# A change to a kernel

A Trainium2 kernel in raw Bass. Each change is traced through the code before it is run; then its result is given, and at the end why.

## The inputs

From the reference program:

~~~python
D_MODEL = 1024
BATCH = 1
SEQ = 512
DEPTH = 1
N_BRANCH = 4
D_MIX = D_MODEL // N_BRANCH
HEAD_A = 64
H_A = D_MIX // HEAD_A
LORA_W = 32
LORA_A = 32
LORA_V = 32
LORA_G = 64
LNX_EPS = 64e-5
CHUNK = 128
GROUP_B = 64
G_B = D_MIX // GROUP_B
CONV_K = 3
GROUP_D = 16
G_D = D_MIX // GROUP_D
N_STATE = 64
D_FF = 4 * D_MODEL
EPS = 1e-6
LN_EPS = 1e-5
A_COLS = 3 * D_MIX + LORA_W + LORA_A + LORA_G
B_COLS = 2 * D_MIX
C_COLS = 3 * D_MIX
D_COLS = D_MIX
GATE_COLS = N_BRANCH * D_MODEL
OFF_B = A_COLS
OFF_C = OFF_B + B_COLS
OFF_D = OFF_C + C_COLS
OFF_G = OFF_D + D_COLS
N_IN = OFF_G + GATE_COLS
DEPTH_2 = 2
HEAD_DIM = 64
N_HEADS_TOTAL = D_MODEL // HEAD_DIM
N_MEM_HEADS = 4
N_MIX_HEADS = N_HEADS_TOTAL - N_MEM_HEADS
D_MIX_2 = N_MIX_HEADS * HEAD_DIM
D_MEMQ = N_MEM_HEADS * HEAD_DIM
MEM_TOKENS = 256
D_FF_2 = 2816
CONV_WIDTH = 3
ROPE_THETA = 10000.0
Q_BLOCK = 128
DILATED_BRANCHES = ((128, 1), (512, 4), (2048, 16))
N_MIXERS = 2
N_A_LAYERS = (DEPTH_2 + 1) // 2
def setup_inputs(seed=0):
    out = dict(first_inputs(seed))
    for name, value in second_inputs(seed + 1).items():
        if name != "x":
            out[name + "_2"] = value
    return out
def setup_inputs(seed=0):
    import zlib
    import numpy as np
    out = dict(_drawn_inputs(seed))
    spreads = {}
    factors = {'rwkv_w2': 8.0,
     'rwkv_a0': 8.0,
     'rwkv_kk': 2.952,
     'rwkv_ka': 2.771,
     'rwkv_lnx_w': 5.404,
     'rwkv_lnx_b': 8.0,
     'sg_ln_w': 5.601,
     'sg_ln_b': 8.0,
     'sg_bs': 3.898,
     's5_a_re': 64.0,
     's5_a_im': 64.0,
     's5_b_re': 64.0,
     's5_b_im': 64.0,
     's5_c_re': 64.0,
     's5_c_im': 64.0,
     's5_log_dt': 64.0,
     'norm_mem_2': 4.68,
     'conv_b_2': 2.759}
    for name, (base, spread) in spreads.items():
        noise = np.random.default_rng([zlib.crc32(name.encode()), seed]).standard_normal(out[name].shape)
        drawn = base * np.exp(spread * noise) if base else spread * noise
        out[name] = __import__('jax').numpy.asarray(drawn.astype(out[name].dtype))
    for name, factor in factors.items():
        out[name] = (out[name] * factor).astype(out[name].dtype)
    return out
~~~

## The kernel

This version passes the check below. Parts that the changes do not touch are left out, as marked.

~~~python
from contextlib import ExitStack
import numpy as np
import concourse.bass as bass
from concourse import mybir
from concourse.alu_op_type import AluOpType as ALU
F32 = mybir.dt.float32
F32R = mybir.dt.float32r
ACT = mybir.ActivationFunctionType
AX = mybir.AxisListType
P = 128
T = 512
D = 1024
KT = D // P
DM = 256
H_A, HD = 4, 64
C = 32
# ... lines 17 to 21 left out
NH, NMH = 12, 4
MT = 256
QB = T // P
S5T = 8
Q = 8
NQ = T // Q
SLOTS, BANKS, ADA = 4, 4, 4
# ... lines 29 to 43 left out
def vec_columns():
# ... lines 45 to 48 left out
    at, cols = 0, {}
    for name, n in sizes:
        cols[name] = (at, n)
        at += n
    return cols, at
VEC, NVEC = vec_columns()
def const_columns():
    sizes = [("ident", 128), ("ones", 128), ("hsum", 128), ("lt", 64), ("gt", 64), ("ge", 64),
             ("stack", 64), ("sum32", 32), ("hm", 2), ("rot", 128)]
    at, cols = 0, {}
    for name, n in sizes:
        cols[name] = (at, n)
        at += n
    return cols, at
# ... lines 63 to 67 left out
P_SETS = 3
# ... lines 69 to 74 left out
def build(nc, A, out):
# ... lines 76 to 81 left out
    with ExitStack() as ctx:
# ... lines 83 to 107 left out
        banks8 = ctx.enter_context(nc.psum_tensor("ps", [P, 8, T], F32))
        ps = [banks8[:, i, :] for i in range(8)]
        PA, PB, PC, PD = ps[4:]
# ... lines 111 to 113 left out
        u_dram = nc.dram_tensor("s5_u", (8, 16, 2, Q, NQ), F32, kind="Internal").ap()
        y_dram = nc.dram_tensor("s5_y", (Q, 16, 2, 8, NQ), F32, kind="Internal").ap()
# ... lines 116 to 144 left out
        rw_bd = place([("ab", (NCK, 64)), ("akT", (NCK, 64)), ("vt", (NCK, 64)), ("rbT", (NCK, 64)),
                       ("rkT", (NCK, 64)), ("tT", (NCK, 64)), ("kt", (NCK, P))], at=base_at)
# ... lines 147 to 157 left out
        sg_m["vt"] = sg_m["sq"].rearrange("p k (n c) -> p k n c", n=QB)
        assert sg_m["end"] <= sol_at
        s5_m = place([("e", (2, S5T, P)), ("toep", (16, Q, 16)), ("g", (2, S5T, P)), ("u_turned", (16, NQ)),
                      ("w", (4, T)), ("u", (2, Q, NQ))])
        assert s5_m["end"] == base_at
        s5_m.update(place([("f", (2, S5T, P)), ("tmp", (S5T, P)), ("bb", (2, S5T, 16)), ("b_in", (2, S5T, 16)),
                           ("c_in", (2, S5T, 16)), ("kern", (16, 16))], at=6144))
        assert s5_m["end"] == base_at
        s5_m.update(place([("ct", (S5T, NQ)), ("st", (S5T, NQ)), ("dec", (S5T, NQ)), ("pw", (2, S5T, Q + 1)), ("row", (S5T, NQ // 2))],
                          at=sol_at))
        s5_m["toep_in"] = arena[:, 6144:6144 + 16 * P].rearrange("p (j x) -> p j x", j=Q)
        s5_m["y_turned"], s5_m["y"], s5_m["sum"] = s5_m["u_turned"], s5_m["w"][:, 0:2], s5_m["w"][:, 2:4]
# ... lines 170 to 182 left out
        at_m = place([("q", (NP + NMP, T)), ("k", (NP, T)), ("km", (NMP, MT)), ("v", (QB, NH * HD)),
# ... lines 184 to 199 left out
        state = work[:, 2, 0:6 * HD].rearrange("p (a b c) -> p a b c", a=3, b=2)
        chain_y = work[:, 3, 0:2 * HD].rearrange("p (a b) -> p a b", a=2)
# ... lines 202 to 207 left out
        def _(sp):
# ... lines 209 to 237 left out
            for r in range(Q):
                for k in range(2):
                    sp.dma_start(s5_m["u_turned"][16 * r:16 * r + 16, 8 * k:8 * k + 8, :],
# ... lines 241 to 278 left out
            for layer in range(2):
# ... lines 280 to 284 left out
                else:
                    sp.wait_ge(S("forget_parts"), 1)
                    sp.wait_ge(S("tile"), n_fox_done)
                    for g in range(2):
                        for part in range(3):
                            sp.dma_start(h_lo[64 * g + part:64 * g + part + 1, 0:NP, :].bitcast(F32),
                                         work[g:NH:2, part, :]).then_inc(S("forget_in"), 16)
# ... lines 292 to 325 left out
        def _(dve):
# ... lines 327 to 330 left out
            def need(name, by=1):
                dve.wait_ge(S(name), n.next(name, by))
# ... lines 333 to 389 left out
                n.value["bank"] += tiles
# ... lines 391 to 403 left out
            def modulation(group, groups=1):
                need("ada_total", groups)
                cols = slice(8 * group, 8 * (group + groups))
                total = PD[:, 256:264] if group == 2 else PA[:, cols]
                do(dve.tensor_tensor(mod[:, cols], total, V("ada_b", 8 * group, 8 * groups), ALU.add))
# ... lines 409 to 414 left out
            def vector_recurrence():
                v, bd, sol = rw_in, rw_bd, rw_sol
# ... lines 417 to 456 left out
                pad = lambda name, k, g: rw_pad[name][64 * g:64 * g + 64, k, :, g, :]
                pc = small[:, 25:29, :].rearrange("p a b -> p (a b)").rearrange("p (k n) -> p k n", k=2)
                for k in range(2):
                    need("rw_exp")
                    for g in range(2):
                        do(dve.tensor_tensor(pad("r", k, g), half(v["r"][:, k], g), half(e[:, 0], g), ALU.mult))
# ... lines 463 to 465 left out
                    for g in range(2):
                        do(dve.scalar_tensor_tensor(pad("a", k, g), half(kk[:, k], g), -1.0, half(e[:, 1], g), ALU.mult, ALU.mult))
                    need("rw_exp")
                    for g in range(2):
                        do(dve.tensor_tensor(pad("b", k, g), half(v["a"][:, k], g), half(e[:, 0], g), ALU.mult))
                        do(dve.tensor_tensor(pad("k", k, g), half(v["k"][:, k], g), half(e[:, 0], g), ALU.mult), "rw_padded")
                def bd_copy(dst, mask=None, per=8, name=None):
                    for q in range(NCK // per):
                        need("bd")
                        i = n.value["bd"] - 1
# ... lines 476 to 482 left out
                bd_copy(bd["ab"], K("lt"))
                do(dve.memset(small[:, 39, :], 0.0), "ab_scores")
                bd_copy(bd["akT"], K("gt"))
                bd_copy(bd["rkT"], K("ge"))
                bd_copy(bd["rbT"], K("ge"))
                do(dve.memset(bd["tT"], 0.0), "tT_clear")
                bd_copy(bd["kt"], per=4)
                for k in range(2):
                    for g in range(2):
                        do(dve.tensor_copy(pad("k", k, g), half(v["v"][:, k], g)), "v_padded")
                bd_copy(bd["vt"])
# ... lines 494 to 518 left out
                do(dve.memset(state, 0.0), "state_set")
                for c in range(NCK):
                    now, then = c % 2, 1 - c % 2
                    for p in range(2):
                        do(dve.tensor_scalar(state[:, 2, p, :], state[:, now, p, :], pc[:, p, c:c + 1], None, ALU.mult))
                    need("rec_y", 2)
                    do(dve.tensor_copy(chain_y[0:64, 0, :], ps[4][0:64, 0:HD]), "rec_y_copied")
                    step_beside()
                    need("rec_sa", 2)
                    do(dve.tensor_copy(chain_y[0:64, 1, :], ps[6][0:64, 0:HD]), "rec_sa_copied")
                    step_beside()
                    for p in range(2):
# ... lines 531 to 533 left out
                        do(dve.scalar_tensor_tensor(state[:, then, p, :], ps[4 + p][:, P:P + HD], pc[:, p, c:c + 1], state[:, 2, p, :],
                                                    ALU.mult, ALU.add), "state_set")
# ... lines 536 to 540 left out
                o, sq = sol["o"], bd["ab"]
                mean, var = small[:, 29:31, :].rearrange("p a b -> p (a b)"), small[:, 31:33, :].rearrange("p a b -> p (a b)")
                spread = lambda s: s.unsqueeze(2).broadcast_to((P, NCK, HD))
                do(dve.tensor_reduce(mean, o, AX.X, ALU.add))
                do(dve.tensor_scalar(mean, mean, 1.0 / HD, None, ALU.mult))
# ... lines 546 to 548 left out
                do(dve.tensor_scalar(var, var, 1.0 / HD, LNX_EPS, ALU.mult, ALU.add), "rw_var")
# ... lines 550 to 553 left out
                over = lambda at: vec[:, at:at + HD].unsqueeze(1).broadcast_to((P, NCK, HD))
# ... lines 555 to 565 left out
            def vector_layer(layer):
# ... lines 567 to 594 left out
                for name, dst in (("q", q), ("k", kk)):
                    for i in range(NP):
                        if layer == 0:
                            do(dve.scalar_tensor_tensor(dst[:, i, :], tile()[:], HD ** -0.5 if name == "q" else 1.0, rstd,
# ... lines 599 to 617 left out
                if layer == 0:
# ... lines 619 to 629 left out
                    part = lambda i: work[0:NH, i, :].bitcast(F32R)
                    do(dve.tensor_copy(part(0), f(4)))
                    do(dve.tensor_tensor(f(3), f(4), f(0), ALU.subtract))
                    do(dve.tensor_copy(part(1), f(3)))
                    do(dve.tensor_tensor(part(2), f(3), f(1), ALU.subtract), "forget_parts")
                for i in range(NMP):
                    do(dve.scalar_tensor_tensor(q[:, NP + i, :], tile()[:], HD ** -0.5, rstd, ALU.mult, ALU.mult), "dve_freed")
# ... lines 637 to 712 left out
            for part in TWO_PI:
                do(dve.scalar_tensor_tensor(th, kq, -part, th, ALU.mult, ALU.add))
# ... lines 715 to 748 left out
            wide = lambda v: v.unsqueeze(2).broadcast_to((P, S5T, 16))
# ... lines 750 to 755 left out
            for L in (1, 2, 4):
                last = [pw[:, part, :, L].unsqueeze(2).broadcast_to((P, S5T, L)) for part in range(2)]
                complex_product((pw[:, 0, :, L + 1:2 * L + 1], pw[:, 1, :, L + 1:2 * L + 1]), (pw[:, 0, :, 1:L + 1], pw[:, 1, :, 1:L + 1]), last,
                                tmp[:, :, 0:L])
            by_step = lambda part, first: pw[:, part, :, first:first + Q].unsqueeze(3).broadcast_to((P, S5T, Q, 16))
            by_channel = lambda v: v.unsqueeze(2).broadcast_to((P, S5T, Q, 16))
            blocks4 = lambda v: v.rearrange("p s (j c) -> p s j c", j=Q)
            f = [blocks4(m["f"][:, part]) for part in range(2)]
# ... lines 764 to 809 left out
            while L < NQ:
                over = lambda v: v.unsqueeze(2).broadcast_to((P, S5T, L))
# ... lines 812 to 817 left out
            do(dve.tensor_copy(dec, t1.unsqueeze(2).broadcast_to((P, S5T, NQ))))
# ... lines 819 to 872 left out
            for part in range(2):
                do(dve.tensor_tensor_scan(w[:, 2 + part, :], decay, w[:, part, :], 0.0, ALU.mult, ALU.add))
# ... lines 875 to 934 left out
        def _(act):
# ... lines 936 to 940 left out
            def need(name, by=1):
                act.wait_ge(S(name), n.next(name, by))
# ... lines 943 to 948 left out
                n.value["bank"] += tiles
# ... lines 950 to 1017 left out
            do(act.activation(s5_m["toep"].rearrange("p g j c -> p j g c"), s5_m["toep_in"].rearrange("p j (g c) -> p j g c", c=16), ACT.Copy), "s5_toep")
# ... lines 1019 to 1023 left out
            for k in range(2):
                need("sg_turned")
                do(act.activation(m["vt"][:, k].rearrange("p n c -> p (n c)"), ps[6 + k][:], ACT.Copy), "sg_vt")
            m = s5_m
            need("s5_outputs", 2)
            for g in range(2):
                do(act.activation(m["y_turned"].rearrange("p (s g) n -> p s g n", g=2)[:, :, g, :],
                                  ps[6 + g][:].rearrange("p (s n) -> p s n", n=NQ), ACT.Copy), "s5_out")
            count = [0, 0]
            def gate():
# ... lines 1034 to 1036 left out
                elif 12 <= p < 16:
                    act.wait_ge(S("bd"), 18)
                    act.wait_ge(S("gated"), 12)
                elif 16 <= p < 20:
                    act.wait_ge(S("bd"), 18)
# ... lines 1042 to 1103 left out
            def outputs(c):
                need("rec_o")
                for p in range(2):
                    rows = slice(64 * p, 64 * p + 64)
                    at = P + HD
                    do(act.activation(rw_sol["o"][rows, c, :], ps[6 + p][rows, at:at + HD], ACT.Copy), "rec_o_copied")
# ... lines 1110 to 1125 left out
            for c in range(NCK):
                need("rec_y", 2)
                do(act.activation(chain_y[64:128, 0, :], ps[5][64:128, 0:HD], ACT.Copy), "rec_y_copied1")
                step_beside()
                need("rec_sa", 2)
                do(act.activation(chain_y[64:128, 1, :], ps[7][64:128, 0:HD], ACT.Copy), "rec_sa_copied1")
# ... lines 1132 to 1153 left out
            for layer in range(2):
# ... lines 1155 to 1167 left out
                else:
                    for i in range(12):
# ... lines 1170 to 1172 left out
                        do(act.activation(rope_t[:, i % 2, :], bank[:], ACT.Copy, scale=HD ** -0.5 if i < 6 else 1.0), "rope_copied")
# ... lines 1174 to 1233 left out
        def _(pe):
# ... lines 1235 to 1238 left out
            def need(name, by=1):
                pe.wait_ge(S(name), n.next(name, by))
# ... lines 1241 to 1245 left out
            def product_steps(slot, blocks, hi, lo, owner, width=T, first_block=0, ready=None, first=True):
# ... lines 1247 to 1249 left out
                for k in range(blocks):
                    if ready is not None:
                        ready(k)
                    cols = slice(P * (first_block + k), P * (first_block + k) + P)
                    for i, (w, a) in enumerate(((w_hi, hi), (w_hi, lo), (w_lo, hi))):
                        mm = pe.matmul(bank, w[:, slot, cols], a(k), start=(k == 0 and i == 0), stop=(k == blocks - 1 and i == 2))
                        if first and k == 0 and i == 0 and piece[0] > 1:
                            mm.then_inc(S("w_used"), 1)
                    if k % 2 and k < blocks - 1:
                        yield
                mm.then_inc(S("tile"), 1)
# ... lines 1261 to 1275 left out
            def modulation(group):
# ... lines 1277 to 1279 left out
                for k in range(8):
                    mm = pe.matmul(total[:, k:k + 1], room["sum"][:, group % 2, P * k:P * k + P], K("ones")[:, 0:1],
                                   start=(group > 0), stop=True, skip_group_check=True)
                mm.then_inc(S("ada_total"), 1)
            def modulation_piece(q):
                pe.wait_ge(S(f"ada_in{q % ADA}"), 16 * (q // ADA + 1))
                for k in range(8):
                    mm = pe.matmul(PA[:, k:k + 1], ada_first["ada"][:, q % ADA, P * k:P * k + P],
                                   small[:, 0, q:q + 1], start=(q == 0 and k == 0), stop=False, skip_group_check=True)
                mm.then_inc(S("ada_taken"), 1)
# ... lines 1290 to 1298 left out
            def turn_values(i, width, layer):
# ... lines 1300 to 1307 left out
                for b in range(width // P):
                    mm = pe.transpose(ps[6 + i % 2][:, P * b:P * b + P], rope_t[:, i % 2, P * b:P * b + P], K("ident"))
                mm.then_inc(S("v_turned"), 1)
            def attention(layer):
# ... lines 1312 to 1316 left out
                def scores(u):
# ... lines 1318 to 1322 left out
                    half = lambda g: slice(64 * g, 64 * g + 64)
                    for g in range(2):
                        keys = at_m["k"][half(g), pair, 0:width] if pair < NP else at_m["km"][half(g), pair - NP, :]
                        mm = pe.matmul(bank(g)[:, 0:width], at_m["q"][half(g), pair, P * qb:P * qb + P], keys,
                                       start=True, stop=not fox)
                    if fox:
                        for g in range(2):
                            pe.matmul(bank(g)[:, 0:width], parts_r[half(g), :], h_lo[half(g), pair, 0:width], start=False, stop=False)
                        for g in range(2):
                            mm = pe.matmul(bank(g)[:, P * qb:P * qb + P], eye_r[:], causal_r[:], start=False, stop=True)
                    mm.then_inc(S("scores"), 1)
                def pair_output(pair):
# ... lines 1335 to 1338 left out
                    for b in range(blocks):
                        q0 = P * b if pair < NP else 0
                        for g in range(2):
                            at = HD * (2 * pair + g)
                            values = at_m["v"][:, b, at:at + HD] if pair < NP else at_m["vm"][:, b, at - HD * NH:at - HD * NH + HD]
                            mm = pe.matmul(ps[6 + pair % 2][64 * g:64 * g + 64, q0:T], values, pt[pair % 2][:, g, b, q0:T],
                                           start=(b == 0), stop=(b == blocks - 1))
                    mm.then_inc(S("head_out"), 1)
                if layer:
                    pe.wait_ge(S("mask_in"), 16)
                scores(0)
                scores(1)
                for u, (pair, qb, width, _) in enumerate(UNITS):
                    if u + 2 < len(UNITS):
                        scores(u + 2)
                    for g in range(2):
                        pe.wait_ge(S("probs"), 2 * (before + u) + g + 1)
                        if u:
                            pe.wait_ge(S("probs_kept"), 2 * (before + u - 1) + g + 1)
                        for b in range(width // P):
                            mm = pe.transpose(ps[4 + g][:, P * b:P * b + P], probs[u % P_SETS][:, g, P * b:P * b + P], K("ident"))
                        mm.then_inc(S("probs_turned"), 1)
                    if qb == 0 and pair:
                        pair_output(pair - 1)
                pair_output(NP + NMP - 1)
            pe.wait_ge(S("con_in"), 32)
            pe.wait_ge(S("c_act"), 1)
            for q in range(ADA_PE):
                modulation_piece(q)
            squares[0] += KT
            pe.wait_ge(S("square_used"), KT)
            pe.matmul(PB[:], K("ones"), work[:, 2, :], start=True, stop=True).then_inc(S("squares_total"), 1)
            m = s5_m
            halves = [slice(0, 64), slice(64, 128)]
            pe.wait_ge(S("s5_f"), 1)
            for i in range(4):
                for s in range(4):
                    mm = pe.transpose(ps[i][:, P * s:P * s + P], m["f"][:, i // 2, 4 * (i % 2) + s, :], K("ident"))
                mm.then_inc(S("s5_turned"), 1)
            for s in range(S5T):
                for part in range(2):
                    for g in range(2):
                        mm = pe.matmul(ps[6 + g][:, 16 * s:16 * s + 16], m["f"][halves[g], part, s, :], m["c_in"][halves[g], part, s, :],
                                       start=(part == 0), stop=(part == 1))
            mm.then_inc(S("s5_products"), 2)
            modulation(0)
            modulation(1)
            pe.wait_ge(S("s5_e"), 4)
            project(10, ["dve_freed"] * 6 + ["act_freed"] * 4, ready=h_tile)
            modulation(2)
            m = sg_m
            project(1, "s5_u")
            pe.wait_ge(S("act_freed"), 4)
            for k in range(2):
                mm = pe.matmul(PA[:], K("ones"), m["z"][:, 2 + k, :], start=(k == 0), stop=(k == 1))
            mm.then_inc(S("sg_sums"), 1)
            project(1, "s5_u")
            for k in range(2):
                need("sg_square")
                mm = pe.matmul(PB[:], K("ones"), m["sq"][:, k, :], start=(k == 0), stop=(k == 1))
            mm.then_inc(S("sg_sums"), 1)
            project(1, "dve_freed")
            for k in range(2):
                need("sg_normed")
                for b in range(QB):
                    mm = pe.transpose(ps[6 + k][:, P * b:P * b + P], m["z"][:, 2 + k, P * b:P * b + P], K("ident"))
                mm.then_inc(S("sg_turned"), 1)
            project(1, "dve_freed")
            need("sg_w_masked")
            for k in range(2):
                need("sg_vt")
                for g in range(2):
                    for b in range(QB):
                        mm = pe.matmul(ps[4 + k][64 * g:64 * g + 64, P * b:P * b + P], m["vt"][:, k, b, 64 * g:64 * g + 64],
                                       m["ws"][:, 2 * k + g, :], start=True, stop=True)
                mm.then_inc(S("sg_mixed"), 1)
            project(1, "dve_freed")
            m = s5_m
            pe.wait_ge(S("s5_u_in"), 32 * Q)
            pe.wait_ge(S("sg_y"), 2)
            for s in range(S5T):
                for part in range(2):
                    for g in range(2):
                        mm = pe.matmul(ps[4 + part][halves[g], NQ * s:NQ * s + NQ], m["e"][:, part, s, halves[g]], m["u_turned"][:, 2 * s + g, :],
                                       start=True, stop=True)
# ... lines 1424 to 1438 stand in the diff
                y = (lambda k: g_hi[:, 2 * b + k, :], lambda k: g_lo[:, 2 * b + k, :])
                for q in range(tiles // 4):
                    slot = open_piece()
                    for i in range(4):
                        product(slot, 2, *y, "gated", first_block=2 * i, first=(i == 0))
            v, bd = rw_in, rw_bd
            project(2, "gate")
            pe.wait_ge(S("lora_in"), 16)
            pe.wait_ge(S("rw_m"), 2)
            pe.wait_ge(S("s5_out"), 2)
            def adapted(rows, first_bank, after=None):
                for k in range(2):
                    if after is not None:
                        pe.wait_ge(S(after), k + 1)
                    pe.matmul(ps[first_bank + k][:], lora[rows, P * k:P * k + P], v["m"][rows, :],
                              start=True, stop=True).then_inc(S("rw_adapted"), 1)
            adapted(slice(0, 32), 4)
            adapted(slice(32, 64), 6)
            project(2, "gate")
            adapted(slice(64, 128), 4, "rw_decay")
            pe.wait_ge(S("conv_y"), 2)
            branch_out(0, 4)
            for k in range(2):
                need("rw_kk_square")
                pe.wait_ge(S("rw_g"), k + 1)
                pe.matmul(ps[4 + k][:], K("hsum"), v["e"][:, k], start=True, stop=True).then_inc(S("rw_head_sum"), 1)
            project(4, "gate")
            for k in range(2):
                need("rw_rk")
                pe.wait_ge(S("rw_a"), k + 1)
                pe.matmul(ps[6 + k][:], K("hsum"), v["e"][:, k], start=True, stop=True).then_inc(S("rw_head_sum"), 1)
            branch_out(0, 4)
            pe.wait_ge(S("rw_padded"), 4)
            banks = [0]
            def blocks(lhs, rhs, width, per):
                for q in range(NCK // per):
                    i = banks[0]
                    if i >= 4:
                        pe.wait_ge(S("bd_used"), i - 3)
                    banks[0] += 1
                    for c in range(per):
                        for p in range(2):
                            mm = pe.matmul(ps[4 + i % 4][64 * p:64 * p + 64, width * c:width * c + width], lhs(p, per * q + c),
                                           rhs(p, per * q + c), start=True, stop=True)
                    mm.then_inc(S("bd"), 1)
            pad = lambda name: (lambda p, c: rw_pad[name][:, p, c].rearrange("a h t -> a (h t)"))
            blocks(pad("a"), pad("b"), 64, 8)
            project(1, "gate")
            blocks(pad("k"), pad("a"), 64, 8)
            project(1, "gate")
            blocks(pad("k"), pad("r"), 64, 8)
            project(1, "gate")
            blocks(pad("b"), pad("r"), 64, 8)
            project(1, "gate")
            blocks(pad("k"), lambda p, c: K("ident"), P, 4)
            pe.wait_ge(S("v_padded"), 4)
            blocks(pad("k"), lambda p, c: K("stack"), 64, 8)
            blocks(pad("b"), lambda p, c: K("ident"), P, 4)
            branch_out(1, 4)
            project(4, "gate")
            project(4, "gate")
            def beside():
                y = lambda b: (lambda k: g_hi[:, 2 * b + k, :], lambda k: g_lo[:, 2 * b + k, :])
                slot = open_piece()
                for i in range(4):
                    yield from product_steps(slot, 2, *y(1), "gated", first_block=2 * i, first=(i == 0))
                for _ in range(4):
                    yield from product_steps(open_piece(), 8, *h, "gate")
                    slot = open_piece()
                    for i in range(4):
                        yield from product_steps(slot, 2, *y(2), "glu_gate" if i % 2 else "gated", first_block=2 * i, first=(i == 0))
                for _ in range(4):
                    yield from product_steps(open_piece(), 8, *h, "gate")
            steps = beside()
            pe.wait_ge(S("tT_in"), 16 * 8)
            pe.wait_ge(S("bd_used"), 18)
            pe.wait_ge(S("s5_y"), 2)
            rows = halves
            at_s, at_o = slice(P, P + HD), slice(P + HD, P + 2 * HD)
# ... lines 1518 to 1525 stand in the diff
                    need("rec_o_copied", 2)
                for p in range(2):
                    need("rec_y_copied1" if p else "rec_y_copied")
                    pe.matmul(ps[6 + p][rows[p], 0:HD], bd["tT"][rows[p], c, :], chain_y[rows[p], 0, :],
                              start=True, stop=True).then_inc(S("rec_sa"), 1)
# ... lines 1531 to 1542 stand in the diff
                pass
            project(4, "gate")
            pe.wait_ge(S("o_padded"), 2)
            opad = rw_pad["a"].rearrange("p a n h c -> p (a n h c)").rearrange("p (n x) -> p n x", n=NCK)
            for p in range(2):
                rows = slice(64 * p, 64 * p + 64)
                for c in range(NCK):
                    mm = pe.matmul(ps[4 + p][:, C * c:C * c + C], opad[rows, c, :], K("sum32")[rows, :], start=True, stop=True)
                mm.then_inc(S("rw_o"), 1)
            pe.wait_ge(S("rw_out"), 2)
            branch_out(3, 8)
            project(7, "x_done", ready=lambda k: need("merged"))
            modulation(3)
            project(1, "x_done")
            modulation(4)
            g = (of(g_hi), of(g_lo))
            hidden = lambda k: need("hidden")
            total_squares(work[:, 2, :])
            for group in range(FF_GROUPS):
                project(8, "hidden_relu", ready=h_tile if group == 0 else None)
                project(2, "x_done", operand=g, ready=hidden)
                if group == 0:
                    modulation(5)
                project(6, "x_done", operand=g)
            n.next("x_done", 8)
            for layer in range(2):
                if layer == 0:
                    project(1, "dve_freed", ready=h_tile)
                    total_squares(work[:, 2, :], count=2 * KT)
                    total_squares(work[:, 3, :], count=0, bank=PA)
                    project(9, "dve_freed")
                    total_squares(mem_total, MT)
                    project(2, "dve_freed")
                else:
                    for i in range(12):
                        project(1, "rope_copied", ready=h_tile if i == 0 else None)
                        if i == 0:
                            total_squares(work[:, 2, :])
                        else:
                            swap(i - 1)
                        if i == 9:
                            total_squares(mem_total, MT)
                    swap(11)
                for i in range(6):
                    project(1, "v_scaled")
                    if i:
                        turn_values(i - 1, T, layer)
                turn_values(5, T, layer)
                project(3 if layer == 0 else 2, "dve_freed")
                mem = (lambda k: mn(g_hi, k), lambda k: mn(g_lo, k))
                project(2, "dve_freed", operand=mem, width=MT, ready=lambda k: need("mem_ready"))
                for i in range(2):
                    project(1, "v_copied", operand=mem, width=MT)
                    if i:
                        turn_values(6, MT, layer)
                turn_values(7, MT, layer)
                attention(layer)
                pe.wait_ge(S("heads"), (NP + NMP) * (layer + 1))
                project(8, "x_done", operand=g)
                for group, pairs in enumerate(FF2_GROUPS):
                    if group == 0:
                        project(1, "conv_scaled", ready=h_tile)
                        total_squares(work[:, 2, :])
                    project(2 * pairs - (group == 0), "conv_scaled")
                    project(8, "x_done", operand=g, blocks=pairs, ready=hidden)
            total_squares(work[:, 2, :])
def pieces_of(w):
    k = w.shape[0] // P
    out = np.zeros((w.shape[1] // P, P, D), w.dtype)
    out[:, :, :k * P] = w.reshape(k, P, -1, P).transpose(2, 1, 0, 3).reshape(-1, P, k * P)
    return out
def small_pieces_of(w):
    return w.reshape(2, P, -1, 4, P).transpose(2, 1, 3, 0, 4).reshape(-1, P, D)
def columns(v):
    return v.reshape(-1, P).T
def constants():
    i, j = np.arange(P)[:, None], np.arange(64)[None, :]
    same = (i // C % 2) == (j // C)
    rot = np.zeros((P, P))
    for k in range(P):
        if k % HD < HD // 2:
            rot[k, k + HD // 2] = 1
        else:
            rot[k, k - HD // 2] = -1
    con = {"ident": np.eye(P), "ones": np.ones((P, P)), "hsum": np.kron(np.eye(2), np.ones((HD, HD))),
           "lt": same & (j % C < i % C), "gt": same & (j % C > i % C), "ge": same & (j % C >= i % C),
           "stack": (i % HD) == j, "sum32": (i % C) == np.arange(C)[None, :], "hm": (i // C % 2) == np.arange(2)[None, :],
# ... lines 1630 to 1639 left out
    inv = (np.float32(1.0) / np.float32(10000.0) ** (np.arange(0, HD, 2, dtype=np.float32) / np.float32(HD))).astype(np.float32)
# ... lines 1641 to 1647 left out
def layout(i):
# ... lines 1649 to 1665 left out
    for g in range(FF_GROUPS):
        cut = slice(g * D, g * D + D)
        stream += [pieces_of(first["ffn_w1"][:, cut]), pieces_of(first["ffn_w2"][cut])]
    dmix = NH * HD
# ... lines 1670 to 1682 left out
    vec = {"c": columns(i["c"][0]), "ada_b": columns(f["ada_b"]), "g_mix": columns(f["norm_mix_g"]), "mu": columns(f["rwkv_mu"]),
# ... lines 1684 to 1693 left out
           "lnx_w": np.repeat(f["rwkv_lnx_w"].reshape(H_A, HD), C, axis=0), "lnx_b": np.repeat(f["rwkv_lnx_b"].reshape(H_A, HD), C, axis=0)}
    b = np.stack([f["s5_b_re"], f["s5_b_im"]])
    c = np.stack([f["s5_c_re"], f["s5_c_im"]])
    arrays = dict(
# ... lines 1698 to 1700 left out
        s5_b=b.reshape(2, S5T, P, 16).transpose(2, 0, 1, 3), s5_c=c.transpose(0, 1, 3, 2).reshape(2, S5T, P, 16).transpose(2, 0, 1, 3),
# ... lines 1702 to 1714 left out
~~~

## The check

Each version is built for the chip and then run in the instruction-level simulator with its race detector on. The run must end, and the outputs must be finite and agree with the reference within bounds. A version can fail by a data race, a semaphore race, a deadlock, NaN or inf, wrong values, a read of memory that it has not written, or a refusal by the build. The simulator fills memory that was never written with NaN and refuses most reads of bytes that still belong to an earlier tile. The race detector takes semaphore waits and drains, with what follows from them, as order. Queue order serves between TensorE's matmuls and transposes, except in the row-tile case below; on another engine it does not order a compute instruction's write after an earlier compute instruction's read, whatever the distance. It also counts as data races, when nothing orders them, two engines on one PSUM bank and 32-partition quadrant, reads included; two matmuls from different row tiles of one tiling mode into one bank and quadrant; and two Pool instructions in which different Q7 cores both read or both write the same 16 partitions, the cores being counted from each operand's start partition. A wait on an engine's compute instruction covers its earlier compute instructions. Most reads of SBUF or PSUM bytes last written under another tensor's name are refused, padding included.

## Change 1, to the kernel above

~~~diff
--- before.py
+++ after.py
@@ -1424,15 +1424,17 @@
             mm.then_inc(S("s5_inputs"), 2)
             project(2, "dve_freed")
             pe.wait_ge(S("s5_toep"), 1)
+            for s in range(S5T):
+                for g in range(2):
+                    pe.matmul(ps[6 + g][:, NQ * s:NQ * s + NQ], m["toep"][:, 2 * s + g].rearrange("p j c -> p (j c)"), m["u_turned"][:, 2 * s + g, :],
+                              start=(s == 0), stop=False, skip_group_check=True)
             need("s5_states")
             for s in range(S5T):
-                for g in range(2):
-                    cols = slice(NQ * s, NQ * s + NQ)
-                    pe.matmul(ps[6 + g][:, cols], m["toep"][:, 2 * s + g].rearrange("p j c -> p (j c)"), m["u_turned"][:, 2 * s + g, :],
-                              start=True, stop=False)
-                    for part in range(2):
+                for part in range(2):
+                    for g in range(2):
                         mm = pe.matmul(ps[6 + g][:, NQ * s + 1:NQ * s + NQ], m["g"][halves[g], part, s, :],
-                                       m["w"][halves[g], part, NQ * s:NQ * s + NQ - 1], start=False, stop=(part == 1))
+                                       m["w"][halves[g], part, NQ * s:NQ * s + NQ - 1], start=False,
+                                       stop=(part == 1 and s == S5T - 1), skip_group_check=True)
             mm.then_inc(S("s5_outputs"), 2)
             project(2, "dve_freed")
             def branch_out(b, tiles):
@@ -1518,8 +1520,9 @@
             for c in range(NCK):
                 now = c % 2
                 for p in range(2):
+                    pe.matmul(ps[4 + p][rows[p], 0:HD], bd["akT"][rows[p], c, :], bd["vt"][rows[p], c, :], start=True, stop=False)
+                for p in range(2):
                     need("state_set", 1 if c or p == 0 else 0)
-                    pe.matmul(ps[4 + p][rows[p], 0:HD], bd["akT"][rows[p], c, :], bd["vt"][rows[p], c, :], start=True, stop=False)
                     pe.matmul(ps[4 + p][rows[p], 0:HD], pad("a")(p, c), state[:, now, p, :], start=False, stop=True).then_inc(S("rec_y"), 1)
                 next(steps, None)
                 if c:
@@ -1531,12 +1534,15 @@
                 next(steps, None)
                 for p in range(2):
                     pe.matmul(ps[4 + p][:, at_s], bd["kt"][rows[p], c, :], bd["vt"][rows[p], c, :], start=True, stop=False)
+                for p in range(2):
                     need("rec_sa_copied1" if p else "rec_sa_copied")
                     pe.matmul(ps[4 + p][:, at_s], rw_bt[rows[p], c, :], chain_y[rows[p], 1, :], start=False, stop=True).then_inc(S("rec_state"), 1)
                 for p in range(2):
-                    pe.matmul(ps[6 + p][rows[p], at_o], pad("r")(p, c), state[:, now, p, :], start=True, stop=False)
-                    pe.matmul(ps[6 + p][rows[p], at_o], bd["rbT"][rows[p], c, :], chain_y[rows[p], 1, :], start=False, stop=False)
-                    mm = pe.matmul(ps[6 + p][rows[p], at_o], bd["rkT"][rows[p], c, :], bd["vt"][rows[p], c, :], start=False, stop=True)
+                    pe.matmul(ps[6 + p][rows[p], at_o], bd["rbT"][rows[p], c, :], chain_y[rows[p], 1, :], start=True, stop=False)
+                for p in range(2):
+                    pe.matmul(ps[6 + p][rows[p], at_o], bd["rkT"][rows[p], c, :], bd["vt"][rows[p], c, :], start=False, stop=False)
+                for p in range(2):
+                    mm = pe.matmul(ps[6 + p][rows[p], at_o], pad("r")(p, c), state[:, now, p, :], start=False, stop=True)
                 mm.then_inc(S("rec_o"), 1)
                 next(steps, None)
             for _ in steps:
~~~

### Trace

1. The diff, hunk by hunk.
- S5 outputs: the 16 `toep` matmuls into `ps[6]` and `ps[7]` move above `need("s5_states")`. `start` is now only at `s == 0`, and the `g` matmuls become part-major with `skip_group_check=True`.
- Recurrence head: the `akT`·`vt` matmuls for both p, into `ps[4+p][rows[p], 0:64]`, move above `need("state_set", ...)`.
- Recurrence state: both `kt`·`vt` matmuls into `ps[4+p][:, 128:192]` move above the `rec_sa_copied` waits.
- Recurrence output: the three-term sum in `ps[6+p][rows[p], 192:256]` is reordered to `rbT`, `rkT`, `pad("r")`, with p innermost.

2. S5 hunk, bits: does one `start` per bank leave correct sums? The matmul at s=0 writes 128 partitions of `ps[6+g]`, so its `start` clears the bits of all four quadrants over the 2 KiB bank. For s=1..7 the 64-column slices find clear bits and overwrite. By s=7 all 512 columns are written and set. The `g` matmuls, `start=False`, then add on columns 64s+1..64s+63. The Trainium skill's PSUM page gives this as an allowed idiom for disjoint columns. Column 64s keeps the `toep` value, as before. The sums are right.

3. S5 hunk, order: are the banks and operands ready before `s5_states`? The last printed use of `ps[6+k]` is the `sg_turned` transposes, read by ACT into `m["vt"]`. `need("sg_vt")` runs for both k before `sg_mixed`, so those reads are finished. The inputs go to `ps[4+part]`. `u_turned` is covered by `pe.wait_ge(S("s5_u_in"), 32 * Q)`, which is 256 = 16 DMAs × 16, and `toep` by `s5_toep`. The `w` operand is still read after `need("s5_states")`. Row tiles: g=0 (rows 0-63) goes to `ps[6]` and g=1 (rows 64-127) to `ps[7]`, so the two never share a bank. The final matmul carries `s5_outputs`, which covers the earlier ones. This hunk closes on the printed lines.

4. Recurrence head, c=0: is anything still using `ps[4]` or `ps[5]`? NCK = 512/32 = 16, so the block counts are 2+2+2+2+4+2+4 = 18, and `pe.wait_ge(S("bd_used"), 18)` precedes the loop. That covers `akT`, `vt` and the evacuation of the blocks in banks 4 to 7. The printed lines show no fault on the first trip.

5. Recurrence head, c=1: is `ps[4]` free when the moved `akT` matmul writes it?
- At c=0, PE writes `ps[4+p][:, at_s]`, columns 128-191, and increments `rec_state`.
- DVE then executes `scalar_tensor_tensor(state[:, then, p, :], ps[4 + p][:, P:P + HD], ...)` with `"state_set"`. It reads all 128 partitions of bank 4 for p=0 and of bank 5 for p=1.
- `state_set` is 1 after the memset, 2 after p=0 of c=0, and 3 after p=1.
- The old code at c=1 waited for 2 before writing `ps[4]` and for 3 before writing `ps[5]`, so each write followed the DVE read of that bank.
- The new code writes `ps[4][0:64, 0:64]` and `ps[5][64:128, 0:64]` first and only then waits for 2 and 3.
The columns differ (0-63 against 128-191), but the bank and quadrants are the same. The PSUM page of the Trainium skill says that such accesses collide even at disjoint columns.

6. Does any other wait order them? After the `rec_state` matmuls of c=0, PE waits on nothing in the `rec_o` matmuls: their operands need only the copies already awaited. What remains is `next(steps, None)` at the end of the trip. In `product_steps` a yield stands under `if k % 2 and k < blocks - 1`, and one more ends each product. A two-block product therefore yields once, at its end, and an eight-block product yields after k=1, 3 and 5 and at its end. The first `next` of c=0 runs the first two-block `gated` product. The second runs the second one, and the third, at the end of the trip, runs the third `gated` product, k=0 and 1. That step has `ready` None and opens no new weight piece; its one wait, for its bank, is for a `gate` count of ACT from an earlier product, which does not cover the DVE update.

The waits earlier in c=0 (`rec_sa_copied`, `rec_sa_copied1`) are for increments that DVE and ACT make on their copies without waiting for the state update; DVE starts that update after `step_beside()` and `rec_state`. They cannot cover it. The hidden DVE lines 531 to 533 cannot supply a PE wait either.

7. Middle and last trips: later `next` calls also contain waits, for weight pieces and for banks of earlier products, but none at or before the end of a trip covers that trip's DVE state update, so the pattern holds. At c=15 the `akT` write likewise precedes `need("state_set")` for the c=14 updates, with no intervening wait that covers them. The unordered pair occurs on 15 of the 16 trips, for both p.

8. State hunk: are the hoisted `kt` writes safe? `need("rec_y_copied")` and `need("rec_y_copied1")` precede `rec_sa`, so the reads of `ps[4]` and `ps[5]` at columns 0-63 are done. `kt` for p=0 and p=1 lie in different banks, and the following accumulate meets no other `start` in its bank. It closes.

9. Output hunk: `rbT` with `start=True` clears bits only after the `rec_sa` group in that bank is complete and copied (`rec_sa_copied` waits). The earlier `rec_o` reads were awaited by `need("rec_o_copied", 2)`. `state[:, now]` is next written by DVE after `rec_state` of c+1, which follows this matmul. The sum is only reordered, and the last matmul keeps `rec_o`.

10. Weighing: the S5, state and output hunks hold. The head hunk leaves a TensorE write and a VectorE read of bank 4, and again of bank 5, in the same quadrants without any order from c=1 on. Operand readiness and the accumulation bits stay right and no wait is circular, so neither wrong values nor a hang should come first. The forecast is that the race detector reports a PSUM bank conflict between the `akT` matmul and the DVE state update.

Verdict before the run: it fails with a data race (chance of passing: 4 in 100).

### Result

The version failed with a data race.

~~~text
PsumBankConflict: PSUM bank conflict (core 0): DVE READ(ps) and the earlier PE WRITE(ps) both use PSUM bank 4, partitions 0-31, and nothing orders them: the earlier instruction is PE instruction #1506 and engine DVE is only synchronized with PE instructions through #1492.
Prior Instruction I-10976 :  PE Matmult out=[dt.float32@ps_set+2048:[[4096, 64], [1, 64]]] in=[dt.float32@arena_set+12352:[[21504, 64], [1, 64]], dt.float32@arena_set+11328:[[21504, 64], [1, 64]]] start_tensor_calc=True stop_tensor_calc=False tile_size=(64, 64) tile_position=(0, 0) 
Current Instruction I-3269 : DVE TensorScalarPtr wait:S[rec_state]>=1 out=[dt.float32@work_set+1152:[[3072, 128], [1, 64]]] in=[dt.float32@ps_set+2176:[[4096, 128], [1, 64]], dt.float32@small_set+200:[[320, 128], [1, 1]], dt.float32@work_set+1280:[[3072, 128], [1, 64]]] op0=AluOpType.mult reverse0=False op1=AluOpType.add reverse1=False apply_transpose=False is_tensor_scalar_addr=False is_scalar_tensor_tensor=True is_tensor_tensor_scan=False negate_second_output=False  update:S[state_set]++1
~~~

## Trying a fix

Step 5 found it: PE #1506 is the `akT` write of c=1 into bank 4 (offset 2048), and the DVE instruction, waiting on `rec_state>=1`, is the p=0 state update of c=0 reading offset 2176. Each `state_set` wait must precede its `akT` write.

~~~diff
--- before.py
+++ after.py
@@ -1521,7 +1521,7 @@
                 now = c % 2
                 for p in range(2):
+                    need("state_set", 1 if c or p == 0 else 0)
                     pe.matmul(ps[4 + p][rows[p], 0:HD], bd["akT"][rows[p], c, :], bd["vt"][rows[p], c, :], start=True, stop=False)
                 for p in range(2):
-                    need("state_set", 1 if c or p == 0 else 0)
                     pe.matmul(ps[4 + p][rows[p], 0:HD], pad("a")(p, c), state[:, now, p, :], start=False, stop=True).then_inc(S("rec_y"), 1)
                 next(steps, None)
~~~

From c=1 on, the waits are for 2c before `ps[4]` and 2c+1 before `ps[5]`, so each `akT` write follows the DVE read of its bank. The counts stay 1 and 0 at c=0, and both state products follow both waits. The grouping of the `akT` pair and the other hunks remain. No wait becomes circular. The risk left is a second fault in the S5, state or output hunk, where the printed lines show none. Chance of passing: 93 in 100.

The patched version passed the check.

The pass confirms the cause: in the patched version each `akT` write again follows the DVE read of its own bank, so the collision is cured, though nothing was run on a chip. It gives up the `akT` hoist above the waits, and the p=0 state product now also waits for the p=1 update, which its bank does not require. The S5, state and output hunks passed together but were not tested alone.

## Why change 1 failed

The rule comes from the Trainium skill's PSUM page: two engines may not be on one bank and 32-partition quadrant at once, even at different columns. Before the change, `need("state_set", 1 if c or p == 0 else 0)` stood ahead of each bank's `akT` matmul and so guarded its output, although the matmul's operands need nothing from the state.

On a chip the page measures such overlap as `PSUM_COLLISION` with wrong reads; not run here.

The trace in hindsight. Step 5 decided it, with the counts right: 1 after the memset, 2 and 3 after the two updates of c=0. Step 6 excluded any other order, though it argued past DVE lines left out. The 18 blocks and the 256 of `s5_u_in` also recount correctly; NCK = 16 was derived from T and C, its definition being left out. Step 1 is wrong about one matmul of the state hunk: before the change the p=0 `kt` matmul already stood ahead of both `rec_sa_copied` waits, so only the p=1 `kt` matmul moved, above the `rec_sa_copied` wait of p=0. The S5, state and output hunks, which the trace closed, stand in the patched version, so its pass supports those closings under the checker. In the failing run, bank 5 and the later trips were not reported, as the run stopped at the first pair.

To carry over. When a matmul is hoisted above a semaphore wait because its operands do not need that wait, check whether the wait also kept its output's PSUM bank and quadrants clear of another engine's reads and writes there, whichever columns they touch.
